# A change to a kernel

A Trainium2 kernel in Tile for eight cores. Each change is traced through the code before it is run; then its result is given, and at the end why.

## The inputs

From the reference program:

~~~python
D_MODEL = 2048
BATCH = 1
SEQ = 256
DEPTH = 2
GRID_W = 64
MLA_HEADS = 8
Q_LORA = 512
KV_LORA = 512
QK_NOPE = 128
QK_ROPE = 64
V_HEAD = 128
ROPE_THETA = 10000.0
Q_BLOCK = 128
NA_HEADS = 8
NA_HEAD_DIM = 128
NA_KH = 8
NA_KW = 16
D_FF = 4 * D_MODEL
EPS = 1e-6
MLA_W = MLA_HEADS * V_HEAD
NA_W = NA_HEADS * NA_HEAD_DIM
IN_WIDTHS = (Q_LORA, KV_LORA, QK_ROPE, NA_W, NA_W, NA_W, D_MODEL, D_MODEL)
IN_SPLITS = tuple(int(v) for v in np.cumsum(IN_WIDTHS)[:-1])
IN_TOTAL = int(sum(IN_WIDTHS))
kernel_name = "hybrid_mla_natten_sqrelu_encoder"
_drawn_inputs = setup_float32
def setup_float32(seed: int = 0) -> dict:
    key = jax.random.key(0)
    ks = jax.random.split(key, 16)
    f32 = jnp.float32
    def w(k, shape, fan_in):
        return jax.random.normal(k, shape, f32) * fan_in ** -0.5
    def gain(k, shape):
        return 1.0 + 0.01 * jax.random.normal(k, shape, f32)
    return {
        "x": jax.random.normal(ks[0], (BATCH, SEQ, D_MODEL), f32),
        "norm_mix": gain(ks[1], (DEPTH, D_MODEL)),
        "w_in": w(ks[2], (DEPTH, D_MODEL, IN_TOTAL), D_MODEL),
        "norm_qa": gain(ks[3], (DEPTH, Q_LORA)),
        "w_uq": w(ks[4], (DEPTH, Q_LORA, MLA_HEADS * (QK_NOPE + QK_ROPE)), Q_LORA),
        "norm_kva": gain(ks[5], (DEPTH, KV_LORA)),
        "w_ukv": w(ks[6], (DEPTH, KV_LORA, MLA_HEADS * (QK_NOPE + V_HEAD)), KV_LORA),
        "rpb": 0.02 * jax.random.normal(ks[7], (DEPTH, NA_HEADS, 2 * NA_KH - 1, 2 * NA_KW - 1), f32),
        "w_o_mla": w(ks[8], (DEPTH, MLA_W, D_MODEL), MLA_W),
        "w_o_na": w(ks[9], (DEPTH, NA_W, D_MODEL), NA_W),
        "w_out": w(ks[10], (DEPTH, D_MODEL, D_MODEL), D_MODEL),
        "norm_mlp": gain(ks[11], (DEPTH, D_MODEL)),
        "w_ff1": w(ks[12], (DEPTH, D_MODEL, D_FF), D_MODEL),
        "w_ff2": w(ks[13], (DEPTH, D_FF, D_MODEL), D_FF),
        "norm_final": gain(ks[14], (D_MODEL,)),
    }
def setup_float32(seed=0):
    import zlib
    import numpy as np
    out = dict(_drawn_inputs(seed))
    spreads = {}
    factors = {'norm_mix': 8.0,
     'norm_qa': 8.0,
     'norm_kva': 8.0,
     'rpb': 8.0,
     'norm_mlp': 4.886,
     'norm_final': 5.589}
    for name, (base, spread) in spreads.items():
        noise = np.random.default_rng([zlib.crc32(name.encode()), seed]).standard_normal(out[name].shape)
        drawn = base * np.exp(spread * noise) if base else spread * noise
        out[name] = __import__('jax').numpy.asarray(drawn.astype(out[name].dtype))
    for name, factor in factors.items():
        out[name] = (out[name] * factor).astype(out[name].dtype)
    return out
def setup_inputs():
    return {k: jnp.asarray(v).astype(jnp.bfloat16) for k, v in setup_float32(0).items()}
~~~

## The kernel

This version passes the check below. Parts that the changes do not touch are left out, as marked.

~~~python
import numpy as np
import concourse.bass as bass
from concourse import mybir
BF = mybir.dt.bfloat16
HF = mybir.dt.float16
FP = mybir.dt.float32
ALU = mybir.AluOpType
AF = mybir.ActivationFunctionType
AX = mybir.AxisListType
SYNC = (mybir.DependencyClass.Sync, mybir.DependencyReason.SCHED_ONLY)
ALL = ("core_a", "core_b", "hbm")
GROUPS = [list(range(8))]
EPS = 1e-6
D = 2048
S = 256
DEPTH = 2
CHAIN = 4
def input_shard_spec():
    return {
        "w_uq": (None, None, ALL),
        "w_ukv": (None, None, ALL),
        "rpb": (None, ALL, None, None),
        "w_o_mla": (None, None, ALL),
        "w_o_na": (None, None, ALL),
        "w_out": (None, None, ALL),
        "w_ff1": (None, None, ALL),
        "w_ff2": (None, ALL, None),
    }
# ... lines 29 to 36 left out
    cs = np.clip(c - 8, 0, 48)
# ... lines 38 to 46 left out
def kernel(tc, ins, outs):
    nc = tc.nc
    out = outs[0]
    with (
        tc.sbuf_pool(name="const", bufs=1) as cst,
        tc.sbuf_pool(name="wts", bufs=1) as wp,
        tc.sbuf_pool(name="act", bufs=1) as ap,
        tc.sbuf_pool(name="tmp", bufs=1) as tp,
        tc.psum_pool(name="acc", bufs=5) as pa,
        tc.psum_pool(name="sml", bufs=3) as pb,
    ):
        _body(nc, tc, ins, out, cst, wp, ap, tp, pa, pb)
def _body(nc, tc, ins, out, cst, wp, ap, tp, pa, pb):
    def acc(shape=(128, 512), dt=FP):
        return pa.tile(list(shape), dt, name="acc", tag="acc")
    def sml(shape=(128, 512), dt=FP):
        return pb.tile(list(shape), dt, name="sml", tag="sml")
    def tmp(shape, dt, name, bufs=1):
        return tp.tile(list(shape), dt, name=name, tag=name, bufs=bufs)
    E = mybir.EngineType
    region = tc.manual_schedule(engines={E.PE, E.DVE, E.Activation, E.SP})
    region.__enter__()
    mm = nc.tensor.matmul
    xn = ap.tile([128, 2, D], BF, name="xn", tag="me")
# ... lines 71 to 77 left out
    ctab = cst.tile([128, 704], FP, name="ctab")
    nc.scalar.dma_start(out=ctab[:, 448:704], in_=tabs[:, 448:704])
    growa = cst.tile([32, 128], BF, name="growa")
    growb = cst.tile([48, 128], BF, name="growb")
# ... lines 82 to 89 left out
    idf = ctab[:, 448:576]
    idh = cst.tile([128, 128], HF, name="idh")
    idb = cst.tile([128, 128], BF, name="idb")
    jb = cst.tile([128, 128], BF, name="jb")
    onesf = cst.tile([128, 128], FP, name="onesf")
    nc.vector.memset(onesf[:], 1.0)
    mh = cst.tile([128, 4], FP, name="mh")
# ... lines 97 to 99 left out
    W = [{} for _ in range(DEPTH)]
    chain = []
    depth = [CHAIN]
    hold = [None]
    def wdma(dst, src):
        i = nc.sync.dma_start(out=dst, in_=src)
        if len(chain) >= depth[0]:
            tc.add_manual_dep(i.ins, chain[-depth[0]].ins.name, mybir.DependencyInfo(*SYNC), reason="weight stream")
        if hold[0] is not None:
            tc.add_manual_dep(i.ins, hold[0], mybir.DependencyInfo(*SYNC), reason="behind the exchanges")
            hold[0] = None
        chain.append(i)
    wcols = {"c": (0, 128), "q": (1088, 128), "k": (2112, 128), "v": (3136, 128), "ga": (4160, 256), "gb": (6208, 256)}
    def load_in(l, names):
        win = ins["w_in"][l].rearrange("(k p) n -> p k n", p=128)
        for nm in names:
            base, n = wcols[nm]
            wide = 136 if nm == "v" else n
            t = wp.tile([128, 16, wide], BF, name="wi_" + nm, tag="wi_" + nm)
            pieces = 4
            for i in range(pieces):
                ks = slice(i * 16 // pieces, (i + 1) * 16 // pieces)
                wdma(t[:, ks, 0:n], win[:, ks, bass.ds(pid * n + base, n)])
            if nm == "v":
                wdma(t[:, :, 128:136], win[:, :, bass.ds(pid * 8 + 1024, 8)])
            W[l][nm] = t
    def load_up(l):
        w = W[l]
        uq = wp.tile([128, 4, 256], BF, name="uq", tag="uq")
        s = ins["w_uq"][l].rearrange("(k p) n -> p k n", p=128)
        wdma(uq[:, :, 0:192], s)
        wdma(uq[:, :, 192:256], s[:, :, 128:192])
        w["uq"] = uq
        w["ukv"] = wp.tile([128, 4, 256], BF, name="ukv", tag="ukv")
        wdma(w["ukv"][:], ins["w_ukv"][l].rearrange("(k p) n -> p k n", p=128))
    def load_o(l):
        w = W[l]
        to = wp.tile([128, 16, 256], BF, name="ff", tag="ff", bufs=8)
        w["w_o_na"], w["w_o_mla"] = to[:, 0:8], to[:, 8:16]
        w["w_out"] = wp.tile([128, 16, 256], BF, name="ff", tag="ff", bufs=8)
        for nm, k in (("w_o_na", 8), ("w_o_mla", 8), ("w_out", 16)):
            s = ins[nm][l].rearrange("(k p) n -> p k n", p=128)
            for i in range(k // 4):
                wdma(w[nm][:, 4 * i:4 * i + 4], s[:, 4 * i:4 * i + 4])
    def load_ff1(l, q):
        s = ins["w_ff1"][l].rearrange("(k p) n -> p k n", p=128)
        t = wp.tile([128, 16, 256], BF, name="ff", tag="ff", bufs=8)
        for i in range(4):
            wdma(t[:, 4 * i:4 * i + 4], s[:, 4 * i:4 * i + 4, q * 256:(q + 1) * 256])
        W[l].setdefault("ff1", []).append(t)
    def load_ff2(l, q):
        s = ins["w_ff2"][l].rearrange("(j p) n -> p j n", p=128)
        t = wp.tile([128, 8, 512], BF, name="ff", tag="ff", bufs=8)
        for i in range(4):
            wdma(t[:, 2 * i:2 * i + 2], s[:, 2 * i:2 * i + 2, q * 512:(q + 1) * 512])
        W[l].setdefault("ff2", []).append(t)
# ... lines 156 to 160 left out
    skew = nc.dram_tensor("rpb_pad", [30 * 127], BF)
# ... lines 162 to 164 left out
    bias_l = [cst.tile([128, 2, 4, 64], BF, name=f"bias{l}") for l in range(DEPTH)]
    def load_bias(l):
        for qy in range(4):
            base = (l * 15 + 7 - qy) * 127
            v = skew[base:base + 4 * 127]
            src = bass.AP(tensor=v.tensor, offset=v.offset, ap=[[1, 64], [127, 4], [1, 64]])
            nc.sync.dma_start(out=bias_l[l][64 * (qy % 2):64 * (qy % 2) + 64, qy // 2], in_=src)
# ... lines 172 to 182 left out
    gain = cst.tile([128, 80], FP, name="gain")
    def gain_T(rows, n, o):
        p = sml((128, 1024), BF)
        nc.tensor.transpose(p[:, 0:n], rows[:], idb[0:n, 0:n])
        nc.vector.tensor_copy(out=gain[:, o:o + n], in_=p[:, 0:n])
    gmix = lambda l, c: own[:, 2 * l + c:2 * l + c + 1]
    gmlp = lambda l, c: own[:, 4 + 2 * l + c:5 + 2 * l + c]
    gc = lambda l: own[:, 8 + l:9 + l]
    def rsqrt_mean(dst, src, n, fac=None):
        nc.vector.tensor_scalar(out=dst, in0=src, scalar1=1.0 / n if fac is None else fac, scalar2=EPS, op0=ALU.mult, op1=ALU.add)
        nc.gpsimd.tensor_tensor(out=dst, in0=dst, in1=mh[:, 0:dst.free_size()], op=ALU.pow)
    def bcast_mm(nat, dst):
        p = sml()
        mm(p[:, 0:128], nat.broadcast_to([128, 128]), idf, start=True, stop=True)
        nc.scalar.copy(out=dst, in_=p[:, 0:128])
    def sumsq_T(src, n, dst):
        sq = tmp([128, 256], FP, "sq", bufs=2)
        nc.scalar.activation(out=sq[:, 0:n * 128], in_=src, func=AF.Square)
        def fin():
            p = sml()
            for i in range(n):
                mm(p[:, 0:1], sq[:, i * 128:(i + 1) * 128], onesf[:, 0:1], start=(i == 0), stop=(i == n - 1))
            nc.vector.tensor_copy(out=dst, in_=p[:, 0:1])
        return fin
    def send(cc, dst, src, sem):
        inc = cc.remote_dma_broadcast_einops(dst, src, remote_sem=cc.sems[sem], repeat="R p f -> S p R f")
        cc.wait_inc(cc.sems[sem], inc, acquire=[dst])
    def total(dst, src):
        nc.vector.tensor_reduce(out=dst, in_=src.rearrange("p r o -> p (r o)"), axis=AX.X, op=ALU.add)
    ue = ap.tile([128, 2, 8, 2, 128], HF, name="ue", tag="ue")
    uk = lambda h: ue[:, h].rearrange("p r c t -> p (r c) t")
    xs = ap.tile([128, 2, D], HF, name="xs", tag="xe")
    rn = [tmp([128, 1], FP, f"rn{t}") for t in range(2)]
    def sq_part(t):
        ss = tmp([128, 2], FP, f"ss{t}")
        junk = ap.tile([128, D], HF, name="junk", tag="ce")
        CS = 1152
        nc.scalar.activation(out=junk[:, 0:CS], in_=xn[:, t, 0:CS], func=AF.Square, accum_out=ss[:, 0:1])
        nc.vector.scalar_tensor_tensor(out=junk[:, CS:D], in0=xn[:, t, CS:D], scalar=1.0, in1=xn[:, t, CS:D],
                                       op0=ALU.mult, op1=ALU.mult, accum_out=ss[:, 1:2])
        return ss
    def rs_part(t, ss):
        nc.vector.tensor_tensor(out=rn[t][:], in0=ss[:, 0:1], in1=ss[:, 1:2], op=ALU.add)
        rsqrt_mean(rn[t][:], rn[t][:], D)
    def xs_part(t):
        for b in range(2):
            nc.vector.tensor_scalar(out=xs[:, t, b * 1024:(b + 1) * 1024], in0=xn[:, t, b * 1024:(b + 1) * 1024],
                                    scalar1=rn[t][:], scalar2=None, op0=ALU.mult)
    def t_part(t, b):
        p = acc((128, 8, 128), HF)
        for k in range(8):
            nc.tensor.transpose(p[:, k], xs[:, t, (8 * b + k) * 128:(8 * b + k + 1) * 128], idh[:])
        nd = 8 if b == 0 else 2
        nc.vector.tensor_tensor(out=uk(t)[:, 8 * b:8 * b + nd], in0=p[:, 0:nd],
                                in1=gain[:, 8 * b:8 * b + nd].unsqueeze(2).broadcast_to([128, nd, 128]), op=ALU.mult)
        for k in range(8 * b + nd, 8 * b + 8):
            nc.scalar.activation(out=uk(t)[:, k], in_=p[:, k - 8 * b], func=AF.Copy, scale=gain[:, k:k + 1])
    s0 = sq_part(0)
    rs_part(0, s0)
# ... lines 242 to 251 left out
    xown = ap.tile([128, 2, 256], BF, name="xown", tag="xnat")
    nc.gpsimd.tensor_copy(out=xown[:], in_=xn[:, :, bass.ds(gpid * 256, 256)])
    own = cst.tile([128, 10], FP, name="own")
    for l in range(DEPTH):
        nc.vector.tensor_copy(out=own[:, 2 * l:2 * l + 2], in_=gain[:, bass.ds(vpid * 2 + 16 * l, 2)])
        nc.vector.tensor_copy(out=own[:, 4 + 2 * l:6 + 2 * l], in_=gain[:, bass.ds(vpid * 2 + (32 + 16 * l), 2)])
        nc.vector.tensor_copy(out=own[:, 8 + l:9 + l], in_=gain[:, bass.ds(vpid + (64 + 8 * l), 1)])
    nc.vector.tensor_copy(out=jb[:], in_=ctab[:, 576:704])
    xT = ap.tile([128, 2, 2, 128], FP, name="xT", tag="xT")
    rin = [None, None]
    rinv = [None, None]
    rb = [None, None]
    rbn = tmp([128, 2], FP, "rbn")
    rbv = tmp([128, 2], FP, "rbv")
    H = (0, 1)
    def mix_tiles():
        return ap.tile([128, 2, 8, 128], HF, name="ce", tag="ce"), ap.tile([128, 2, 8, 9], FP, name="c2e", tag="c2e")
    for l in range(DEPTH):
        w = W[l]
        last = l == DEPTH - 1
        def proj(p, wt, o, h):
            u = uk(h)
            for k in range(16):
                mm(p, wt[:, k, o:o + 128], u[:, k], start=(k == 0), stop=(k == 15))
        qa = tmp([128, 2, 128], HF, "na0")
        ka = tmp([128, 2, 128], HF, "na1")
        vn = tmp([128, 2, 128], HF, "vn")
        c2 = [tmp([128, 9], FP, f"c2{h}") for h in H]
        kpe = tmp([128, 2, 128], HF, "kpe")
        th = [[tmp([128, 2, 128], HF, f"th{g}{h}") for h in H] for g in "ab"]
        if l == 0:
            ce, c2e = mix_tiles()
            block = tc.collective(replica_groups=GROUPS, shared_outs=[ce[:], c2e[:]], sems=4)
            cc = block.__enter__()
        def lat(h, cc):
            ps = acc()
            proj(ps[:, 0:128], w["c"], 0, h)
            cp = tmp([128, 128], HF, f"cp{h}")
            nc.vector.tensor_scalar(out=cp[:], in0=ps[:, 0:128], scalar1=gc(l), scalar2=None, op0=ALU.mult)
            send(cc, ce[:, h], cp[:], 2 * h)
            return sumsq_T(ps[:, 0:128], 1, c2[h][:, 0:1])
        held = {}
        def na_qk(nm, h, first=None):
            if first is not False:
                ps = acc()
                proj(ps[:, 0:128], w[nm], 0, h)
                held[nm, h] = ps
            if first is True:
                return
            ps = held.pop((nm, h))
            d, sc = (qa, 128 ** -0.5) if nm == "q" else (ka, 1.0)
            if rb[h] is None:
                nc.scalar.mul(d[:, h], ps[:, 0:128], sc)
            else:
                nc.vector.scalar_tensor_tensor(out=d[:, h], in0=ps[:, 0:128], scalar=sc, in1=rb[h], op0=ALU.mult, op1=ALU.mult)
        def na_v(h):
            ps = acc()
            u = uk(h)
            for k in range(16):
                mm(ps[:, 0:136], u[:, k], w["v"][:, k], start=(k == 0), stop=(k == 15))
            sc = rbn[:, h:h + 1]
            nc.scalar.activation(out=c2[h][:, 1:9], in_=ps[:, 128:136], func=AF.Copy, scale=sc)
            nc.scalar.activation(out=vn[:, h], in_=ps[:, 0:128], func=AF.Copy, scale=sc)
            send(cc, c2e[:, h], c2[h][:], 2 * h + 1)
        def k_rope():
            kd = tmp([128, 2, 4, 32], HF, "kd")
            r1 = tmp([128, 2, 64], FP, "r1")
            r2 = tmp([128, 2, 64], FP, "r2")
            four = lambda x: x.rearrange("p h (r i) -> p h r i", i=8)
            for dst, o in ((r1, 0), (r2, 32)):
                for a in range(2):
                    nc.vector.tensor_tensor(out=four(dst[:, :, 32 * a:32 * a + 32]), in0=c2e[:, :, 4 * a:4 * a + 4, 1:9],
                                            in1=four(rnat[:, :, o:o + 32]), op=ALU.mult)
            dup = lambda x: x.unsqueeze(2).broadcast_to([128, 2, 2, 32])
            nc.vector.tensor_tensor(out=kd[:, :, 0:4:3], in0=dup(r1[:, :, 0:32]), in1=dup(r2[:, :, 32:64]), op=ALU.subtract)
            nc.vector.tensor_tensor(out=kd[:, :, 1:3], in0=dup(r1[:, :, 32:64]), in1=dup(r2[:, :, 0:32]), op=ALU.add)
            return kd
        def k_rope_T(kd):
            p = sml((128, 1024), HF)
            for h in H:
                nc.tensor.transpose(p[:, h * 128:(h + 1) * 128], kd[:, h].rearrange("p a b -> p (a b)"), idh[:])
            nc.scalar.copy(out=kpe[:].rearrange("p a b -> p (a b)"), in_=p[:, 0:256])
        def gate(g, h, c):
            ps = acc()
            proj(ps[:, 0:128], w["ga" if g == 0 else "gb"], c * 128, h)
            src = ps[:, 0:128]
            if rb[h] is not None:
                gr = tmp([128, 128], FP, "gr", bufs=2)
                nc.vector.tensor_tensor(out=gr[:], in0=src, in1=rb[h], op=ALU.mult)
                src = gr[:]
            nc.scalar.activation(out=th[g][h][:, c], in_=src, func=AF.Tanh, scale=0.5)
        def soft(pS, scales):
            st = [tmp([128, 4], FP, f"st{t}") for t in H]
            P = [tmp([128, 256], HF, f"P{t}") for t in H]
            sc = [1.0 if scales is None else scales[t] for t in H]
            for t in H:
                nc.vector.reduce_max(out=st[t][:, 0:1], in_=pS[t][:, 0:256], axis=AX.X)
                nc.vector.tensor_scalar(out=st[t][:, 1:2], in0=st[t][:, 0:1], scalar1=sc[t], scalar2=-1.0, op0=ALU.mult, op1=ALU.mult)
                nc.scalar.activation(out=P[t][:], in_=pS[t][:, 0:256], func=AF.Exp, bias=st[t][:, 1:2], scale=sc[t], accum_out=st[t][:, 2:3])
            for t in H:
                nc.vector.reciprocal(out=st[t][:, 3:4], in_=st[t][:, 2:3])
                nc.vector.tensor_scalar(out=P[t][:], in0=P[t][:], scalar1=st[t][:, 3:4], scalar2=None, op0=ALU.mult)
            return P
        def tp_(P, t, act=False):
            PT = tmp([128, 2, 128], HF, f"PT{t}")
            pt = sml((128, 1024), HF)
            for b in range(2):
                nc.tensor.transpose(pt[:, b * 128:(b + 1) * 128], P[:, b * 128:(b + 1) * 128], idh[:])
            if t == 0 or act:
                nc.scalar.copy(out=PT[:].rearrange("p b t -> p (b t)"), in_=pt[:, 0:256])
            else:
                nc.vector.tensor_copy(out=PT[:].rearrange("p b t -> p (b t)"), in_=pt[:, 0:256])
            return PT
        def pv(PT, v, dst, act=False):
            po = sml()
            for t in H:
                for b in range(2):
                    mm(po[:, t * 128:(t + 1) * 128], v[:, b], PT[t][:, b], start=(b == 0), stop=(b == 1))
            if act:
                nc.scalar.copy(out=dst, in_=po[:, 0:256])
            else:
                nc.vector.tensor_copy(out=dst, in_=po[:, 0:256])
        def add_mask(l):
            b = bias_l[l][:].rearrange("p t y x -> p (t y) x")
            nc.vector.tensor_tensor(out=b, in0=b, in1=maskt.unsqueeze(1).broadcast_to([128, 8, 64]), op=ALU.add)
        def scores():
            pS = []
            for t in H:
                p = acc()
                mm(p[:, 0:256], jb[:], bias_l[l][:, t].rearrange("p y x -> p (y x)"), start=True, stop=False)
                mm(p[:, 0:256], qa[:, t], ka[:].rearrange("p a b -> p (a b)"), start=False, stop=True)
                pS.append(p)
            return soft(pS, None)
        if l == 0:
            f0 = lat(0, cc)
            f1 = lat(1, cc)
            na_qk("q", 0)
            f0()
            na_qk("q", 1)
            f1()
            na_qk("k", 0)
            nc.vector.memset(rbn[:], 1.0)
            nc.vector.memset(rbv[:], 1.0 / 512)
            for h in H:
                rt, rbt = tmp([128, 1], FP, f"rin{h}"), tmp([128, 128], FP, f"rin0{h}")
                nc.vector.reciprocal(out=rt[:], in_=rn[h][:])
                bcast_mm(rn[h][:], rbt[:])
                rin[h], rinv[h] = rbt[:], rt[:]
            na_qk("k", 1)
            na_v(0)
            add_mask(0)
            na_v(1)
            block.__exit__(None, None, None)
        else:
            factor, factor_mm = fac
            d0 = factor(0)
            f0 = lat(0, cc)
            factor_mm(0, d0, lambda: (na_qk("q", 0, True), na_qk("k", 0, True)))
            na_qk("q", 0, False)
            na_qk("k", 0, False)
            f0()
            fin_b = res_b()
            na_v(0)
            fin_b()
            gate(0, 0, 0)
            gate(0, 0, 1)
            gate(1, 0, 0)
            d1 = factor(1)
            f1 = lat(1, cc)
            factor_mm(1, d1, lambda: (na_qk("k", 1, True),))
            na_qk("k", 1, False)
            f1()
            na_v(1)
            block.__exit__(None, None, None)
            na_qk("q", 1)
        oen = ap.tile([128, 8, 256], HF, name="oen", tag="oen")
        oem = ap.tile([128, 2, 8, 128], HF, name="oem", tag="oem")
        me = ap.tile([128, 2, 8, 2, 128], HF, name="me", tag="me")
        xe = ap.tile([128, 2, 8, 2, 128], HF, name="xe", tag="xe")
        se = ap.tile([128, 2, 8, 1], FP, name="se", tag="se")
        block = tc.collective(replica_groups=GROUPS, shared_outs=[oen[:], oem[:], me[:], xe[:], se[:]], sems=13)
        cc = block.__enter__()
        Pn = scores()
# ... lines 435 to 437 left out
        qpT = tmp([128, 2, 128], HF, "qpT")
        vm = tmp([128, 2, 128], HF, "vm")
        flat = lambda x: x.rearrange("p a b -> p (a b)")
        pq, pk = acc(), acc()
        for o in range(2):
            for h in H:
                for j in range(4):
                    mm(pq[:, o * 256 + h * 128:o * 256 + (h + 1) * 128], uq[:, j, o * 128:(o + 1) * 128], ce[:, h, j], start=(j == 0), stop=(j == 3))
        for h in H:
            for j in range(4):
                mm(pk[:, h * 128:(h + 1) * 128], ukv[:, j, 0:128], ce[:, h, 4 + j], start=(j == 0), stop=(j == 3))
        for h in H:
            for j in range(4):
                mm(pk[:, 256 + h * 128:256 + (h + 1) * 128], ce[:, h, 4 + j], ukv[:, j, 128:256], start=(j == 0), stop=(j == 3))
        nc.scalar.copy(out=flat(qnT[:]), in_=pq[:, 0:256])
        nc.vector.tensor_tensor(out=flat(qpT[:]), in0=pq[:, 256:512], in1=tq, op=ALU.mult)
        sn = tmp([128, 2, 2], FP, "sn")
        nc.vector.tensor_reduce(out=sn[:], in_=c2e[:, :, :, 0].rearrange("p h (g r) -> p h g r", g=2), axis=AX.X, op=ALU.add)
        nc.vector.tensor_tensor(out=sn[:], in0=sn[:], in1=rbv[:].unsqueeze(2).broadcast_to([128, 2, 2]), op=ALU.mult)
        nc.vector.tensor_scalar(out=sn[:], in0=sn[:], scalar1=EPS, scalar2=None, op0=ALU.add)
        for g in (1, 0):
            nc.gpsimd.tensor_tensor(out=sn[:, :, g], in0=sn[:, :, g], in1=mh[:, 0:2], op=ALU.pow)
        kd = k_rope()
        nc.vector.tensor_tensor(out=sn[:], in0=sn[:], in1=rbn[:].unsqueeze(2).broadcast_to([128, 2, 2]), op=ALU.mult)
        sq_ = tmp([128, 2], FP, "scq")
        nc.vector.tensor_scalar(out=sq_[:], in0=sn[:, :, 0], scalar1=192 ** -0.5, scalar2=None, op0=ALU.mult)
        scq = [sq_[:, h:h + 1] for h in H]
        op_ = tmp([128, 2, 2, 128], HF, "op")
        PT = [tp_(Pn[t], t, True) for t in H]
        if l == 0:
            gate(0, 0, 0)
            gate(0, 0, 1)
        else:
            gate(1, 0, 1)
        k_rope_T(kd)
        skb = tmp([128, 2, 128], FP, "skb")
        p = sml()
        for h in H:
            mm(p[:, h * 128:(h + 1) * 128], sn[:, h, 1:2].broadcast_to([128, 128]), idf, start=True, stop=True)
        nc.scalar.copy(out=flat(skb[:]), in_=p[:, 0:256])
        nc.vector.tensor_tensor(out=flat(knT[:]), in0=pk[:, 0:256], in1=flat(skb[:]), op=ALU.mult)
        pv(PT, vn, flat(op_[:, 0]), True)
        send(cc, oen[:], flat(op_[:, 0]), 0)
        for h in H:
            nc.scalar.activation(out=vm[:, h], in_=pk[:, 256 + h * 128:384 + h * 128], func=AF.Copy, scale=sn[:, h, 1:2])
        pS = []
        for t in H:
            p = acc()
            mm(p[:, 0:256], qpT[:, t], kpe[:].rearrange("p a b -> p (a b)"), start=True, stop=False)
            mm(p[:, 0:256], qnT[:, t], knT[:].rearrange("p a b -> p (a b)"), start=False, stop=True)
            pS.append(p)
        Pm = soft(pS, scq)
        gate(0, 1, 0)
        gate(0, 1, 1)
        if l == 0:
            gate(1, 0, 0)
        PT = [tp_(Pm[t], t) for t in H]
        pv(PT, vm, flat(op_[:, 1]))
        for t in H:
            send(cc, oem[:, t], op_[:, 1, t], 1 + t)
        if l == 0:
            gate(1, 0, 1)
        if l == 0:
            p = sml((128, 2, 2, 128), BF)
            for t in range(2):
                for c in range(2):
                    nc.tensor.transpose(p[:, t, c], xown[:, t, c * 128:(c + 1) * 128], idb[:])
            nc.vector.tensor_copy(out=xT[:], in_=p[:])
        hs = [tmp([128, 8, 128], HF, f"hs{h}") for h in H]
        yr = [ap.tile([128, 8, 256], HF, name=f"yr{h}", tag=f"yr{h}") for h in H]
        def y_na(h):
            t2 = tmp([128, 2, 128], FP, f"t2{h}")
            ps = acc()
            for c in range(2):
                for j in range(8):
                    mm(ps[:, c * 128:(c + 1) * 128], w["w_o_na"][:, j, c * 128:(c + 1) * 128], oen[:, j, h * 128:(h + 1) * 128],
                       start=(j == 0), stop=(j == 7))
            def evict():
                nc.vector.scalar_tensor_tensor(out=t2[:], in0=th[1][h][:], scalar=1.0, in1=ps[:, 0:256].rearrange("p (c t) -> p c t", c=2),
                                               op0=ALU.add, op1=ALU.mult)
                return t2
            return evict
        def y_mla(h, t2, cc):
            t1 = tmp([128, 2, 128], FP, "t1")
            mg = tmp([128, 2, 128], HF, f"mg{h}")
            for c in range(2):
                ps = acc()
                for j in range(8):
                    mm(ps[:, 0:128], w["w_o_mla"][:, j, c * 128:(c + 1) * 128], oem[:, h, j], start=(j == 0), stop=(j == 7))
                nc.vector.scalar_tensor_tensor(out=t1[:, c], in0=th[0][h][:, c], scalar=1.0, in1=ps[:, 0:128], op0=ALU.add, op1=ALU.mult)
                nc.vector.tensor_tensor(out=mg[:, c], in0=t1[:, c], in1=t2[:, c], op=ALU.add)
                send(cc, me[:, h, :, c], mg[:, c], 3 + 2 * h + c)
        sent = [None]
        def w_out(h, cc):
            ps = [acc() for _ in range(2)]
            for ci in range(2):
                for c in range(2):
                    for r in range(8):
                        mm(ps[c][:, 0:128], w["w_out"][:, 2 * r + ci, c * 128:(c + 1) * 128], me[:, h, r, ci],
                           start=(r == 0 and ci == 0), stop=(r == 7 and ci == 1))
            xg = tmp([128, 2, 128], HF, f"xg{h}")
            sx = tmp([128, 1], FP, f"sx{h}")
            for c in range(2):
                nc.vector.scalar_tensor_tensor(out=xT[:, h, c], in0=ps[c][:, 0:128], scalar=0.5, in1=xT[:, h, c], op0=ALU.mult, op1=ALU.add)
                i = nc.vector.scalar_tensor_tensor(out=xg[:, c], in0=xT[:, h, c], scalar=gmlp(l, c), in1=rin[h], op0=ALU.mult, op1=ALU.mult)
                sent[0] = i.ins.name
                send(cc, xe[:, h, :, c], xg[:, c], 7 + 2 * h + c)
            fin = sumsq_T(xT[:, h].rearrange("p c t -> p (c t)"), 2, sx[:])
            def done():
                fin()
                send(cc, se[:, h], sx[:], 11 + h)
            return done
        def ff1(h, jj):
            ps = [acc() for _ in range(2)]
            order = [(j2, ci) for ci in range(2) for j2 in range(2)] if jj == 0 else [(j2, ci) for j2 in range(2) for ci in range(2)]
            for j2, ci in order:
                for r in range(8):
                    mm(ps[j2][:, 0:128], w["ff1"][jj][:, 2 * r + ci, j2 * 128:(j2 + 1) * 128], xe[:, h, r, ci],
                       start=(r == 0 and ci == 0), stop=(r == 7 and ci == 1))
            for j2 in range(2):
                zr = tmp([128, 128], FP, "zr", bufs=3)
                nc.scalar.activation(out=zr[:], in_=ps[j2][:, 0:128], func=AF.Relu, scale=0.25)
                nc.vector.tensor_tensor(out=hs[h][:, 2 * jj + j2], in0=zr[:], in1=zr[:], op=ALU.mult)
        def ff2_part(h, r, first=False):
            wt = w["ff2"][r // 2]
            o = 256 * (r % 2)
            if last:
                ps = acc()
                for j in range(8):
                    mm(ps[:, 0:256], hs[h][:, j], wt[:, j, o:o + 256], start=(j == 0), stop=(j == 7))
                parts = [(slice(0, 256), ps[:, 0:256])]
            elif first:
                pc = [acc() for _ in range(2)]
                for js in (range(7), range(7, 8)):
                    for c in range(2):
                        for j in js:
                            mm(pc[c][:, 0:128], wt[:, j, o + c * 128:o + c * 128 + 128], hs[h][:, j], start=(j == 0), stop=(j == 7))
                parts = [(slice(c * 128, (c + 1) * 128), pc[c][:, 0:128]) for c in range(2)]
            else:
                ps = acc()
                for c in range(2):
                    for j in range(8):
                        mm(ps[:, c * 128:(c + 1) * 128], wt[:, j, o + c * 128:o + c * 128 + 128], hs[h][:, j],
                           start=(j == 0), stop=(j == 7))
                parts = [(slice(0, 256), ps[:, 0:256])]
            for cs, p in parts:
                if r % 2:
                    nc.vector.tensor_copy(out=ys[h][:, r, cs], in_=p)
                else:
                    nc.scalar.copy(out=ys[h][:, r, cs], in_=p)
        def exchange(dst, src, cc, sem):
            inc = cc.remote_dma_broadcast_einops(dst, src, remote_sem=cc.sems[sem], rearrange="R P S F -> S P R F")
            cc.wait_inc(cc.sems[sem], inc, acquire=[dst])
        def fold(h):
            ps = acc()
            for r in range(8):
                mm(ps[:, 0:256], idh[:], yr[h][:, r], start=(r == 0), stop=(r == 7))
            return ps
        rm = [tmp([128, 1], FP, f"rm{h}") for h in H]
        rm2 = [tmp([128, 1], FP, f"rm2{h}") for h in H]
        ri = [tmp([128, 1], FP, f"ri{h}") for h in H]
        ys = [tmp([128, 8, 256], HF, f"ys{h}") for h in H]
        rf2 = [tmp([128, 128], FP, f"rf2{h}") for h in H] if not last else None
        rmb = [tmp([128, 128], FP, f"rmb{h}") for h in H] if not last else None
        xnat = ap.tile([128, 2, 256], FP, name="xnat", tag="xnat") if last else None
        ta = y_na(0)()
        eb = y_na(1)
        gate(1, 1, 0)
        y_mla(0, ta, cc)
        gate(1, 1, 1)
        y_mla(1, eb(), cc)
        if not last:
            load_ff2(l, 2)
        f0 = w_out(0, cc)
        if last:
            hold[0] = sent[0]
            load_ff2(l, 1)
            load_ff2(l, 2)
        f1 = w_out(1, cc)
        load_ff2(l, 3)
        if not last:
            load_in(l + 1, ["c", "q", "k", "v", "ga"])
            load_up(l + 1)
            load_in(l + 1, ["gb"])
        def stats():
            for h in H:
                total(rm[h][:], se[:, h])
                rsqrt_mean(rm[h][:], rm[h][:], D)
                nc.vector.tensor_tensor(out=rm2[h][:], in0=rm[h][:], in1=rinv[h], op=ALU.mult)
                nc.vector.tensor_scalar(out=rm2[h][:], in0=rm2[h][:], scalar1=rm2[h][:], scalar2=16.0, op0=ALU.mult, op1=ALU.mult)
                if not last:
                    nc.vector.reciprocal(out=ri[h][:], in_=rm[h][:])
        def rm_bcast():
            for h in H:
                bcast_mm(rm[h][:], rmb[h][:])
                bcast_mm(rm2[h][:], rf2[h][:])
        def to_nat():
            for t in H:
                p = sml()
                for c in range(2):
                    nc.tensor.transpose(p[:, c * 128:(c + 1) * 128], xT[:, t, c], idf)
                nc.vector.tensor_copy(out=xnat[:, t], in_=p[:, 0:256])
        ff1(0, 0)
        f0()
        f1()
        block.__exit__(None, None, None)
        ff1(0, 1)
        if not last:
            ff1(1, 0)
            ff1(1, 1)
        ff1(0, 2)
        stats()
        ff1(0, 3)
        if not last:
            add_mask(1)
        se = ap.tile([128, 2, 8, 2 if last else 1], FP, name="se2", tag="se2")
        if not last:
            ue = ap.tile([128, 2, 8, 2, 128], HF, name="ue", tag="ue")
            ce, c2e = mix_tiles()
            block = tc.collective(replica_groups=GROUPS, shared_outs=[yr[0][:], yr[1][:], ue[:], se[:], ce[:], c2e[:]], sems=13)
            cc = block.__enter__()
            def factor(h):
                rn, rv, rt = rbn[:, h:h + 1], rbv[:, h:h + 1], tmp([128, 1], FP, f"rin{h}")
                total(rn, se[:, h])
                rsqrt_mean(rn, rn, D)
                nc.vector.reciprocal(out=rt[:], in_=rn)
                nc.vector.tensor_tensor(out=rn, in0=rn, in1=ri[h][:], op=ALU.mult)
                nc.vector.tensor_scalar(out=rv, in0=rn, scalar1=rn, scalar2=1.0 / 512, op0=ALU.mult, op1=ALU.mult)
                rinv[h] = rt[:]
                return rn
            def factor_mm(h, rn, before):
                before()
                rbt = tmp([128, 128], FP, f"rb{h}")
                bcast_mm(rn, rbt[:])
                rb[h] = rbt[:]
                nc.vector.tensor_tensor(out=rmb[h][:], in0=rmb[h][:], in1=rbt[:], op=ALU.mult)
                rin[h] = rmb[h][:]
            def residual(h, l=l):
                ps = fold(h)
                y = tmp([128, 2, 128], FP, "y")
                us = tmp([128, 2, 128], HF, f"mg{h}")
                sx = tmp([128, 1], FP, f"sx{h}")
                nc.vector.tensor_tensor(out=y[:], in0=ps[:, 0:256].rearrange("p (c t) -> p c t", c=2),
                                        in1=rf2[h][:].unsqueeze(1).broadcast_to([128, 2, 128]), op=ALU.mult)
                nc.vector.tensor_tensor(out=xT[:, h], in0=y[:], in1=xT[:, h], op=ALU.add)
                for c in range(2):
                    nc.vector.scalar_tensor_tensor(out=us[:, c], in0=xT[:, h, c], scalar=gmix(l + 1, c), in1=rmb[h][:],
                                                   op0=ALU.mult, op1=ALU.mult)
                send(cc, ue[:, h].rearrange("p r c t -> p r (c t)"), us[:].rearrange("p c t -> p (c t)"), 7 + 2 * h)
                fin = sumsq_T(xT[:, h].rearrange("p c t -> p (c t)"), 2, sx[:])
                def done():
                    fin()
                    send(cc, se[:, h], sx[:], 8 + 2 * h)
                return done
            ff1(1, 2)
            rm_bcast()
# ... lines 694 to 698 left out
            exchange(yr[0][:], ys[0][:], cc, 11)
            depth[0] = 3
            load_o(l + 1)
            load_ff1(l + 1, 0)
            load_ff1(l + 1, 1)
            for r in range(8):
                if r == 3:
                    fin_a = residual(0)
                ff2_part(1, r)
                if r == 4:
                    fin_a()
            exchange(yr[1][:], ys[1][:], cc, 12)
            res_b = lambda: residual(1)
            fac = (factor, factor_mm)
            for q in range(2, 4):
                load_ff1(l + 1, q)
            load_ff2(l + 1, 0)
        else:
            gf = tmp([128, 256], BF, "gf")
            nc.gpsimd.dma_start(out=gf[:], in_=ins["norm_final"][bass.ds(gpid * 256, 256)].partition_broadcast(128))
            fe = ap.tile([128, 2, 8, 256], BF, name="fe", tag="ue")
            fin = ap.tile([128, 2, D], BF, name="fin", tag="xe")
            half = lambda t, c: t[:].rearrange("p r f -> p (r f)")[:, c * 1024:(c + 1) * 1024].rearrange("p (r f) -> p r f", f=128)
            sfs = [tmp([128, 2], FP, f"sf{t}") for t in H]
            fss = [tmp([128, 256], BF, f"fs{t}") for t in H]
            nc.vector.memset(sfs[0][:], 0.0)
            def ff2_cols(c, r):
                ps = acc()
                o = 256 * (r % 2) + c * 128
                for j in range(8):
                    mm(ps[:, 0:128], hs[1][:, j], w["ff2"][r // 2][:, j, o:o + 128], start=(j == 0), stop=(j == 7))
                if r % 2:
                    nc.vector.tensor_copy(out=half(ys[1], c)[:, r], in_=ps[:, 0:128])
                else:
                    nc.scalar.copy(out=half(ys[1], c)[:, r], in_=ps[:, 0:128])
            def finish(t, c0, n, src, acc_to, sem, sums):
                cs = slice(c0, c0 + n)
                ps = acc()
                for r in range(8):
                    mm(ps[:, 0:n], idh[:], src[:, r], start=(r == 0), stop=(r == 7))
                nc.vector.scalar_tensor_tensor(out=xnat[:, t, cs], in0=ps[:, 0:n], scalar=rm2[t][:], in1=xnat[:, t, cs],
                                               op0=ALU.mult, op1=ALU.add)
                sq = tmp([128, 256], FP, "sq", bufs=2)
                nc.scalar.activation(out=sq[:, 0:n], in_=xnat[:, t, cs], func=AF.Square, accum_out=sfs[t][:, acc_to:acc_to + 1])
                nc.vector.tensor_tensor(out=fss[t][:, cs], in0=xnat[:, t, cs], in1=gf[:, cs], op=ALU.mult)
                if sums:
                    send(cc, se[:, t], sfs[t][:], 6 + t)
                send(cc, fe[:, t, :, cs], fss[t][:, cs], sem)
            def final(t, pieces):
                rf = tmp([128, 1], FP, f"rf{t}")
                total(rf[:], se[:, t])
                rsqrt_mean(rf[:], rf[:], D)
                fl = fe[:, t].rearrange("p r f -> p (r f)")
                A = 1664
                n = A // pieces
                nc.scalar.activation(out=fin[:, t, A:2048], in_=fl[:, A:2048], func=AF.Copy, scale=rf[:])
                for k in range(pieces):
                    ks = slice(k * n, (k + 1) * n)
                    nc.vector.tensor_scalar(out=fin[:, t, ks], in0=fl[:, ks], scalar1=rf[:], scalar2=None, op0=ALU.mult)
                    nc.sync.dma_start(out=out[0, t * 128:(t + 1) * 128, ks], in_=fin[:, t, ks])
                nc.scalar.dma_start(out=out[0, t * 128:(t + 1) * 128, A:2048], in_=fin[:, t, A:2048])
            with tc.collective(replica_groups=GROUPS, shared_outs=[yr[0][:], yr[1][:], fe[:], se[:]], sems=8) as cc:
                for r in range(8):
                    if r == 3:
                        to_nat()
                    ff2_part(0, r)
                exchange(yr[0][:], ys[0][:], cc, 0)
                for jj in range(4):
                    ff1(1, jj)
                    if jj == 2:
                        finish(0, 0, 256, yr[0], 0, 3, True)
                for c in range(2):
                    for r in range(8):
                        if c == 1 and r == 2:
                            final(0, 1)
                        if c == 1 and r == 6:
                            finish(1, 0, 128, half(yr[1], 0), 0, 4, False)
                        ff2_cols(c, r)
                    exchange(half(yr[1], c), half(ys[1], c), cc, 1 + c)
                finish(1, 128, 128, half(yr[1], 1), 1, 5, True)
            final(1, 2)
    region.__exit__(None, None, None)
~~~

## The check

Each version is built for the chip and then run in the instruction-level simulator with its race detector on. The run must end, and the outputs must be finite and agree with the reference within bounds. A version can fail by a data race, a semaphore race, a deadlock, NaN or inf, wrong values, a read of memory that it has not written, or a refusal by the build. The simulator fills memory that was never written with NaN and refuses most reads of bytes that still belong to an earlier tile. Tile gives a tile its slot at its first write; tiles of one tag take their slots in the order in which the code first writes them, while other ready work may be reordered; a deadlock over slots is found when the kernel is built.

## Change 1, to the kernel above

~~~diff
--- before.py
+++ after.py
@@ -259,7 +259,7 @@
     nc.vector.tensor_copy(out=jb[:], in_=ctab[:, 576:704])
     xT = ap.tile([128, 2, 2, 128], FP, name="xT", tag="xT")
     rin = [None, None]
-    rinv = [None, None]
+    rinv = tmp([128, 2], FP, "rinv")
     rb = [None, None]
     rbn = tmp([128, 2], FP, "rbn")
     rbv = tmp([128, 2], FP, "rbv")
@@ -331,15 +331,19 @@
             for h in H:
                 nc.tensor.transpose(p[:, h * 128:(h + 1) * 128], kd[:, h].rearrange("p a b -> p (a b)"), idh[:])
             nc.scalar.copy(out=kpe[:].rearrange("p a b -> p (a b)"), in_=p[:, 0:256])
-        def gate(g, h, c):
+        def gate(g, h, c, defer=False):
             ps = acc()
             proj(ps[:, 0:128], w["ga" if g == 0 else "gb"], c * 128, h)
-            src = ps[:, 0:128]
-            if rb[h] is not None:
-                gr = tmp([128, 128], FP, "gr", bufs=2)
-                nc.vector.tensor_tensor(out=gr[:], in0=src, in1=rb[h], op=ALU.mult)
-                src = gr[:]
-            nc.scalar.activation(out=th[g][h][:, c], in_=src, func=AF.Tanh, scale=0.5)
+            def evict():
+                src = ps[:, 0:128]
+                if rb[h] is not None:
+                    gr = tmp([128, 128], FP, "gr", bufs=2)
+                    nc.vector.tensor_tensor(out=gr[:], in0=src, in1=rb[h], op=ALU.mult)
+                    src = gr[:]
+                nc.scalar.activation(out=th[g][h][:, c], in_=src, func=AF.Tanh, scale=0.5)
+            if defer:
+                return evict
+            evict()
         def soft(pS, scales):
             st = [tmp([128, 4], FP, f"st{t}") for t in H]
             P = [tmp([128, 256], HF, f"P{t}") for t in H]
@@ -393,10 +397,10 @@
             nc.vector.memset(rbn[:], 1.0)
             nc.vector.memset(rbv[:], 1.0 / 512)
             for h in H:
-                rt, rbt = tmp([128, 1], FP, f"rin{h}"), tmp([128, 128], FP, f"rin0{h}")
-                nc.vector.reciprocal(out=rt[:], in_=rn[h][:])
+                rbt = tmp([128, 128], FP, f"rin0{h}")
+                nc.vector.reciprocal(out=rinv[:, h:h + 1], in_=rn[h][:])
                 bcast_mm(rn[h][:], rbt[:])
-                rin[h], rinv[h] = rbt[:], rt[:]
+                rin[h] = rbt[:]
             na_qk("k", 1)
             na_v(0)
             add_mask(0)
@@ -451,17 +455,18 @@
                 mm(pk[:, 256 + h * 128:256 + (h + 1) * 128], ce[:, h, 4 + j], ukv[:, j, 128:256], start=(j == 0), stop=(j == 3))
         nc.scalar.copy(out=flat(qnT[:]), in_=pq[:, 0:256])
         nc.vector.tensor_tensor(out=flat(qpT[:]), in0=pq[:, 256:512], in1=tq, op=ALU.mult)
-        sn = tmp([128, 2, 2], FP, "sn")
-        nc.vector.tensor_reduce(out=sn[:], in_=c2e[:, :, :, 0].rearrange("p h (g r) -> p h g r", g=2), axis=AX.X, op=ALU.add)
-        nc.vector.tensor_tensor(out=sn[:], in0=sn[:], in1=rbv[:].unsqueeze(2).broadcast_to([128, 2, 2]), op=ALU.mult)
-        nc.vector.tensor_scalar(out=sn[:], in0=sn[:], scalar1=EPS, scalar2=None, op0=ALU.add)
-        for g in (1, 0):
-            nc.gpsimd.tensor_tensor(out=sn[:, :, g], in0=sn[:, :, g], in1=mh[:, 0:2], op=ALU.pow)
+        sa = tmp([128, 2, 2], FP, "sa")
+        snk, snq = tmp([128, 2], FP, "snk"), tmp([128, 2], FP, "snq")
+        nc.vector.tensor_reduce(out=sa[:], in_=c2e[:, :, :, 0].rearrange("p h (g r) -> p g h r", g=2), axis=AX.X, op=ALU.add)
+        for dst, g in ((snk, 1), (snq, 0)):
+            nc.vector.tensor_tensor(out=dst[:], in0=sa[:, g], in1=rbv[:], op=ALU.mult)
+        for dst in (snk, snq):
+            nc.vector.tensor_scalar(out=dst[:], in0=dst[:], scalar1=EPS, scalar2=None, op0=ALU.add)
+            nc.gpsimd.tensor_tensor(out=dst[:], in0=dst[:], in1=mh[:, 0:2], op=ALU.pow)
         kd = k_rope()
-        nc.vector.tensor_tensor(out=sn[:], in0=sn[:], in1=rbn[:].unsqueeze(2).broadcast_to([128, 2, 2]), op=ALU.mult)
-        sq_ = tmp([128, 2], FP, "scq")
-        nc.vector.tensor_scalar(out=sq_[:], in0=sn[:, :, 0], scalar1=192 ** -0.5, scalar2=None, op0=ALU.mult)
-        scq = [sq_[:, h:h + 1] for h in H]
+        nc.vector.tensor_tensor(out=snk[:], in0=snk[:], in1=rbn[:], op=ALU.mult)
+        nc.vector.scalar_tensor_tensor(out=snq[:], in0=snq[:], scalar=192 ** -0.5, in1=rbn[:], op0=ALU.mult, op1=ALU.mult)
+        scq = [snq[:, h:h + 1] for h in H]
         op_ = tmp([128, 2, 2, 128], HF, "op")
         PT = [tp_(Pn[t], t, True) for t in H]
         if l == 0:
@@ -473,13 +478,13 @@
         skb = tmp([128, 2, 128], FP, "skb")
         p = sml()
         for h in H:
-            mm(p[:, h * 128:(h + 1) * 128], sn[:, h, 1:2].broadcast_to([128, 128]), idf, start=True, stop=True)
+            mm(p[:, h * 128:(h + 1) * 128], snk[:, h:h + 1].broadcast_to([128, 128]), idf, start=True, stop=True)
         nc.scalar.copy(out=flat(skb[:]), in_=p[:, 0:256])
         nc.vector.tensor_tensor(out=flat(knT[:]), in0=pk[:, 0:256], in1=flat(skb[:]), op=ALU.mult)
         pv(PT, vn, flat(op_[:, 0]), True)
         send(cc, oen[:], flat(op_[:, 0]), 0)
         for h in H:
-            nc.scalar.activation(out=vm[:, h], in_=pk[:, 256 + h * 128:384 + h * 128], func=AF.Copy, scale=sn[:, h, 1:2])
+            nc.scalar.activation(out=vm[:, h], in_=pk[:, 256 + h * 128:384 + h * 128], func=AF.Copy, scale=snk[:, h:h + 1])
         pS = []
         for t in H:
             p = acc()
@@ -488,10 +493,11 @@
             pS.append(p)
         Pm = soft(pS, scq)
         gate(0, 1, 0)
-        gate(0, 1, 1)
         if l == 0:
             gate(1, 0, 0)
+        ev = gate(0, 1, 1, True)
         PT = [tp_(Pm[t], t) for t in H]
+        ev()
         pv(PT, vm, flat(op_[:, 1]))
         for t in H:
             send(cc, oem[:, t], op_[:, 1, t], 1 + t)
@@ -593,9 +599,9 @@
             for r in range(8):
                 mm(ps[:, 0:256], idh[:], yr[h][:, r], start=(r == 0), stop=(r == 7))
             return ps
-        rm = [tmp([128, 1], FP, f"rm{h}") for h in H]
-        rm2 = [tmp([128, 1], FP, f"rm2{h}") for h in H]
-        ri = [tmp([128, 1], FP, f"ri{h}") for h in H]
+        rm = tmp([128, 2], FP, "rm")
+        rm2 = tmp([128, 2], FP, "rm2")
+        ri = tmp([128, 2], FP, "ri")
         ys = [tmp([128, 8, 256], HF, f"ys{h}") for h in H]
         rf2 = [tmp([128, 128], FP, f"rf2{h}") for h in H] if not last else None
         rmb = [tmp([128, 128], FP, f"rmb{h}") for h in H] if not last else None
@@ -611,6 +617,9 @@
         f0 = w_out(0, cc)
         if last:
             hold[0] = sent[0]
+            depth[0] = CHAIN
+            load_ff1(l, 3)
+            load_ff2(l, 0)
             load_ff2(l, 1)
             load_ff2(l, 2)
         f1 = w_out(1, cc)
@@ -620,17 +629,16 @@
             load_up(l + 1)
             load_in(l + 1, ["gb"])
         def stats():
-            for h in H:
-                total(rm[h][:], se[:, h])
-                rsqrt_mean(rm[h][:], rm[h][:], D)
-                nc.vector.tensor_tensor(out=rm2[h][:], in0=rm[h][:], in1=rinv[h], op=ALU.mult)
-                nc.vector.tensor_scalar(out=rm2[h][:], in0=rm2[h][:], scalar1=rm2[h][:], scalar2=16.0, op0=ALU.mult, op1=ALU.mult)
-                if not last:
-                    nc.vector.reciprocal(out=ri[h][:], in_=rm[h][:])
+            nc.vector.tensor_reduce(out=rm[:], in_=se[:].rearrange("p h r o -> p h (r o)"), axis=AX.X, op=ALU.add)
+            rsqrt_mean(rm[:], rm[:], D)
+            nc.vector.tensor_tensor(out=rm2[:], in0=rm[:], in1=rinv[:], op=ALU.mult)
+            nc.vector.scalar_tensor_tensor(out=rm2[:], in0=rm2[:], scalar=16.0, in1=rm2[:], op0=ALU.mult, op1=ALU.mult)
+            if not last:
+                nc.vector.reciprocal(out=ri[:], in_=rm[:])
         def rm_bcast():
             for h in H:
-                bcast_mm(rm[h][:], rmb[h][:])
-                bcast_mm(rm2[h][:], rf2[h][:])
+                bcast_mm(rm[:, h:h + 1], rmb[h][:])
+                bcast_mm(rm2[:, h:h + 1], rf2[h][:])
         def to_nat():
             for t in H:
                 p = sml()
@@ -646,8 +654,9 @@
             ff1(1, 0)
             ff1(1, 1)
         ff1(0, 2)
-        stats()
         ff1(0, 3)
+        if not last:
+            stats()
         if not last:
             add_mask(1)
         se = ap.tile([128, 2, 8, 2 if last else 1], FP, name="se2", tag="se2")
@@ -657,13 +666,12 @@
             block = tc.collective(replica_groups=GROUPS, shared_outs=[yr[0][:], yr[1][:], ue[:], se[:], ce[:], c2e[:]], sems=13)
             cc = block.__enter__()
             def factor(h):
-                rn, rv, rt = rbn[:, h:h + 1], rbv[:, h:h + 1], tmp([128, 1], FP, f"rin{h}")
+                rn, rv = rbn[:, h:h + 1], rbv[:, h:h + 1]
                 total(rn, se[:, h])
                 rsqrt_mean(rn, rn, D)
-                nc.vector.reciprocal(out=rt[:], in_=rn)
-                nc.vector.tensor_tensor(out=rn, in0=rn, in1=ri[h][:], op=ALU.mult)
+                nc.vector.reciprocal(out=rinv[:, h:h + 1], in_=rn)
+                nc.vector.tensor_tensor(out=rn, in0=rn, in1=ri[:, h:h + 1], op=ALU.mult)
                 nc.vector.tensor_scalar(out=rv, in0=rn, scalar1=rn, scalar2=1.0 / 512, op0=ALU.mult, op1=ALU.mult)
-                rinv[h] = rt[:]
                 return rn
             def factor_mm(h, rn, before):
                 before()
@@ -710,9 +718,7 @@
             exchange(yr[1][:], ys[1][:], cc, 12)
             res_b = lambda: residual(1)
             fac = (factor, factor_mm)
-            for q in range(2, 4):
-                load_ff1(l + 1, q)
-            load_ff2(l + 1, 0)
+            load_ff1(l + 1, 2)
         else:
             gf = tmp([128, 256], BF, "gf")
             nc.gpsimd.dma_start(out=gf[:], in_=ins["norm_final"][bass.ds(gpid * 256, 256)].partition_broadcast(128))
@@ -736,7 +742,7 @@
                 ps = acc()
                 for r in range(8):
                     mm(ps[:, 0:n], idh[:], src[:, r], start=(r == 0), stop=(r == 7))
-                nc.vector.scalar_tensor_tensor(out=xnat[:, t, cs], in0=ps[:, 0:n], scalar=rm2[t][:], in1=xnat[:, t, cs],
+                nc.vector.scalar_tensor_tensor(out=xnat[:, t, cs], in0=ps[:, 0:n], scalar=rm2[:, t:t + 1], in1=xnat[:, t, cs],
                                                op0=ALU.mult, op1=ALU.add)
                 sq = tmp([128, 256], FP, "sq", bufs=2)
                 nc.scalar.activation(out=sq[:, 0:n], in_=xnat[:, t, cs], func=AF.Square, accum_out=sfs[t][:, acc_to:acc_to + 1])
@@ -759,6 +765,8 @@
                 nc.scalar.dma_start(out=out[0, t * 128:(t + 1) * 128, A:2048], in_=fin[:, t, A:2048])
             with tc.collective(replica_groups=GROUPS, shared_outs=[yr[0][:], yr[1][:], fe[:], se[:]], sems=8) as cc:
                 for r in range(8):
+                    if r == 1:
+                        stats()
                     if r == 3:
                         to_nat()
                     ff2_part(0, r)
@@ -769,7 +777,7 @@
                         finish(0, 0, 256, yr[0], 0, 3, True)
                 for c in range(2):
                     for r in range(8):
-                        if c == 1 and r == 2:
+                        if c == 0 and r == 3:
                             final(0, 1)
                         if c == 1 and r == 6:
                             finish(1, 0, 128, half(yr[1], 0), 0, 4, False)
~~~

### Trace

1. The hunks in order.
- `rinv` becomes one FP [128,2] tile instead of a list.
- `gate` gains `defer`, which returns its eviction (acc PSUM tile, `gr`, Tanh).
- The l=0 branch writes `rinv[:, h:h+1]`.
- `sn`/`scq` are replaced by `sa` [128,2,2], `snk` [128,2] and `snq` [128,2]; the broadcast matmul, the `vm` scale and `scq` follow.
- `gate(1,0,0)` moves ahead of `gate(0,1,1)`, whose eviction comes after the `tp_` calls.
- `rm`, `rm2`, `ri` become [128,2].
- In the last layer `load_ff1(l,3)` and `load_ff2(l,0)` move behind `w_out(0)`, with `depth[0] = CHAIN`.
- `stats` becomes joint over h and reduces `se[:]`; `rm_bcast` and `factor` are re-indexed.
- The `stats()` call is conditional on `not last`; for the last layer it moves into the final collective at r=1.
- `finish` reads `rm2[:, t:t+1]`.
- `final(0,1)` moves from c=1,r=2 to c=0,r=3.

2. `rinv`. Is it written before each read? At l=0 the h loop writes columns 0 and 1 by `nc.vector.reciprocal(out=rinv[:, h:h + 1], in_=rn[h][:])`, and `stats()` at l=0 reads `rinv[:]` later on the same engine. At l=1 `factor(0)` and `factor(1)` rewrite both columns before that layer's `stats()`. The tile is allocated once and never rebound, so the name stays good. Semaphores between these dependent accesses are generated from the tile accesses.

3. Sums. `c2e[:, :, :, 0]` is [128,2,8]; split with g=2 and permuted to p g h r it is [128,2,2,4], and reducing X gives [128,2,2], matching `sa`. `sa[:, g]` is [128,2] over h, as `rbv` is. g=1 feeds `snk` (the kva half, cores 4 to 7), g=0 feeds `snq`, the same halves as before. The Pool `pow` takes two SBUF [128,2] operands; no PSUM is involved, which GpSimd could not reach. Then `snk *= rbn` and `snq = snq * 192**-0.5 * rbn`: the same product as the old chain. `snk[:, h:h+1].broadcast_to([128,128])` has the role of the old `sn[:, h, 1:2]`. The values agree.

4. The deferred gate. Can the acc pool of 5 stall? `pq`, `pk` and the two `pS` tiles have their readers issued by this point: `pk` is last read by the `vm` activations, the `pS` tiles by the Exp. `gate(0,1,0)` and `gate(1,0,0)` evict at once. `gate(0,1,1)` holds one slot while `tp_` takes only sml tiles, and `ev()` comes before any further acc tile. No circular wait forms. `rb[h]` is read at eviction, and at l=1 both entries are set already, while at l=0 both are None. `th[0][1][:, 1]` is still written before `y_mla(1, ...)` reads it.

5. Weight ring, tag `ff`, 8 slots. The last layer's tiles are `to`, `w_out`, ff1 0 to 3, ff2 0 to 3, ten in all. Layer 0's tail loads `load_o`, ff1 0, 1 and now 2, five tiles. Behind `w_out(0)` come ff1_3, ff2_0, ff2_1, ff2_2, and after `w_out(1)` ff2_3. Ordinal i reuses the slot of ordinal i−8: ff2_2 (ninth) takes `to`'s slot, whose readers `y_na` and `y_mla` are issued already; ff2_3 (tenth) takes `w_out`'s, read by `w_out(1)` issued just before. The others take slots of layer 0's tiles, whose readers are all issued. `W[l]["ff1"]` is appended 0,1,2,3, and `ff1(0,3)` comes later. `hold[0]` attaches to ff1_3's first DMA and points at an `xg` instruction from `w_out(0)`, which depends on none of these tiles. `chain[-4]` points backward. No cycle.

6. Joint stats arithmetic. At l=0 `se` is [128,2,8,1]; "p h r o -> p h (r o)" gives [128,2,8], reduced to [128,2]. `rsqrt_mean` uses `mh[:, 0:2]` of a 4-wide tile. `(rm2*16)*rm2` equals the old `rm2*rm2*16`. At l=0 `stats()` still precedes `se = ap.tile(...)`, after `block.__exit__`, so it reads the sums received on sems 11 and 12.

7. Which `se` does the last layer's `stats()` read? `stats` is a nested function that names `se` without a default argument, so it takes the binding of `_body` at the call. In the old order the call stood ahead of `se = ap.tile([128, 2, 8, 2 if last else 1], FP, name="se2", tag="se2")`. In the new order, for last, `if not last: stats()` skips it, the rebinding runs, and only then `if r == 1: stats()` inside the collective. So `se[:]` is now the se2 tile, [128,2,8,2].

8. Does a shape mismatch stop it? "(r o)" is now 16, so the view is [128,2,16] and still reduces to [128,2]. No shape error arises.

9. Who has written se2 by r=1? Its only writers are `send(cc, se[:, t], sfs[t][:], 6 + t)` inside `finish` with `sums=True`. For t=0 this runs at jj=2, after all eight `ff2_part(0, r)` calls and the exchange; for t=1 it runs after the c loop. Both are later than r=1 in the code, and `wait_inc(..., acquire=[dst])` is attached to them. `shared_outs` names se2 as a destination and puts no values there. The intended data, the MLP sums from `w_out`, sits in the old `se` tile, no longer reachable by that name.

10. What do those bytes hold? The tag se2 has one slot, sized to the larger tile: 2·8·2·4 = 128 bytes per partition. Layer 0's se2 filled 2·8·1·4 = 64 bytes; the other 64 bytes were never written by a tile of this tag. The read covers all 128 bytes, so it meets bytes belonging to layer 0's tile as well as bytes that the new tile has not written. The check refuses such a read.

11. Could this instead be a race with remote writes to se2? A peer sends its sum only after its `finish(0, ...)`, which folds `yr[0]` with parts from every core. This core sends its part after DVE copies of odd r, the r=1 copy being issued after `stats()`'s reduce; VectorE is strict FIFO by the Trainium skill's TensorE page, and the copies' completion feeds the exchange. The reduce is thus ahead of the t=0 sum, and further ahead of the t=1 sum. The order holds; the contents do not.

12. `final(0,1)` at c=0,r=3: reads `se[:,0]` and `fe[:,0]` after `finish(0, ...)` at jj=2, whose sends carry waits with acquire. Peers send theirs before their own `final`, so no ring of waits. The earlier place costs waiting only. `rm2[:, t:t+1]` is a legal per-partition scalar, and is written by `stats()` before `finish`.

13. Weighing: every re-indexed tile, the ring and the moved evictions hold. The last layer's `stats()` certainly reads the rebound `se`, which no instruction has filled by then, on any schedule. Were the bytes let through, NaN or wrong values in `rm2` would follow, but the unwritten read is met first. The forecast is a refused read.

Verdict before the run: it reads memory that it has not written, or goes out of bounds (chance of passing: 3 in 100).

### Result

The version read memory that it had not written, or went out of bounds.

~~~text
concourse.bass_interp.WorkerFailure: Worker process crashed during simulation: 1 (exit code 1), 5 (exit code 1), 7 (exit code 1)
Worker 1 raised RuntimeError: Attempt to read data for sbuf tensor se2_2713 (id: 251) accessed memory that's potentially conflicting with
- se2_1336 (line 662, id: 143)
(The other workers' errors are in this exception's `raised`, and on stderr.)
~~~

## Trying a fix

Steps 7 to 10 found it: `se2_2713` is the last layer's rebound `se`, and `se2_1336`, with line 662, is layer 0's tile whose bytes remain. Workers 1, 5 and 7 crashed. `stats` must keep the MLP sums' tile under its own name; the moved call can stay.

~~~diff
--- before.py
+++ after.py
@@ -629,5 +629,5 @@
             load_up(l + 1)
             load_in(l + 1, ["gb"])
-        def stats():
+        def stats(se=se):
             nc.vector.tensor_reduce(out=rm[:], in_=se[:].rearrange("p h r o -> p h (r o)"), axis=AX.X, op=ALU.add)
             rsqrt_mean(rm[:], rm[:], D)
~~~

The default is taken where `stats` is defined, before the rebinding, so both layers reduce the tile that sems 11 and 12 fill. Its tag differs from se2, and nothing reuses its slot afterwards. Reading it inside the later collective resembles `ff1(1, jj)` reading `xe` there. `rm2` is still written before `finish`. What remains is a fault that the refused read hid, in the `ff` ring or the earlier `final(0, 1)`; both traced clean, so passing is likely. Chance of passing: 88 in 100.

The patched version passed the check.

The run confirms that the last layer's `stats()` now reduces the tile that holds the MLP sums; the patched version was not run on a chip. The patch cures the fault and adds no order. It gives up nothing: the call stays at `if r == 1:`. Giving the later tile its own Python name would also serve, at more printed lines. The other hunks passed only together, so none is proven alone. One sentence above is too wide: that nothing reuses the slot afterwards holds for the last layer's tile. Layer 0's tile shares its tag with layer 1's `se`, which takes its slot, but only after layer 0's `stats()` has read it. The first loads of layer 0's `ff` tiles stand in lines left out, so the ring count of step 5 rests partly on code that is not printed.

## Why change 1 failed

The deciding rule is Python's, and it shows in the code: `def stats()` looks up `se` in the enclosing function when it is called, not when it is defined. Before the change, the call stood ahead of the rebinding in both layers, and that order alone protected the read. The check then adds its own rule: most reads of bytes that still belong to an earlier tile are refused, this one among them.

The result on a chip would be wrong too. By the code, `rm` would come from stale or unfilled bytes, and `rm2` scales the MLP result in `finish`. Not run on a chip.

The trace in hindsight. The forecast was right, by the right cause. Step 7 decided it, with steps 9 and 10, and all three hold on recount.

The message names only the conflict with layer 0's tile and not the 64 bytes that no tile of the tag had written. The patched version keeps the ring order, the deferred gate and the moved `final`, so its run shows no fault in what steps 2 to 6 and 12 trace, in the simulator.

To carry over. When a call to a nested Python function is moved past a rebinding of a name that it reads, check which tile the name denotes at the new call and who has written that tile by then.
